# A change to a kernel

A Trainium2 kernel in Tile. Each change is traced through the code before it is run; then its result is given, and at the end why.

## The inputs

From the reference program:

~~~python
D_MODEL = 1024
BATCH = 1
SEQ = 1024
DEPTH = 2
N_A_LAYERS = DEPTH // 2
N_B_LAYERS = DEPTH - N_A_LAYERS
S5_GROUP = 16
S5_GROUPS = D_MODEL // S5_GROUP
S5_STATE = 64
DT_MIN = 0.001
DT_MAX = 0.1
SB_HEADS = 16
SB_HEAD_DIM = D_MODEL // SB_HEADS
Q_BLOCK = 128
D_FF = 4 * D_MODEL
DEEPNORM_ALPHA = (2.0 * DEPTH) ** 0.25
DEEPNORM_BETA = (8.0 * DEPTH) ** -0.25
LN_EPS = 1e-5
kernel_name = "s5_stickbreaking_yoco_deepnorm"
~~~

The reference program's inputs, by name, type and shape:

~~~text
x: float32 [1, 1024, 1024]
s5_w_in: float32 [1, 1024, 1024]
s5_lambda_re: float32 [1, 64, 64]
s5_lambda_im: float32 [1, 64, 64]
s5_b_re: float32 [1, 64, 64, 16]
s5_b_im: float32 [1, 64, 64, 16]
s5_c_re: float32 [1, 64, 16, 64]
s5_c_im: float32 [1, 64, 16, 64]
s5_d: float32 [1, 1024]
s5_log_step: float32 [1, 64]
s5_w_glu: float32 [1, 1024, 1024]
s5_b_glu: float32 [1, 1024]
s5_w_out: float32 [1, 1024, 1024]
sb_w_kv: float32 [1024, 2048]
sb_w_q: float32 [1, 1024, 1024]
sb_w_out: float32 [1, 1024, 1024]
mlp_w1: float32 [2, 1024, 4096]
mlp_b1: float32 [2, 4096]
mlp_w2: float32 [2, 4096, 1024]
mlp_b2: float32 [2, 1024]
ln_mix_g: float32 [2, 1024]
ln_mix_b: float32 [2, 1024]
ln_mlp_g: float32 [2, 1024]
ln_mlp_b: float32 [2, 1024]
~~~

## The kernel

This version passes the check below. Parts that the changes do not touch are left out, as marked.

~~~python
import math
from contextlib import ExitStack
import concourse.bass as bass
import concourse.tile as tile
from concourse import mybir
from concourse.masks import make_identity
from concourse._compat import with_exitstack
F32 = mybir.dt.float32
F32R = mybir.dt.float32r
AF = mybir.ActivationFunctionType
ALU = mybir.AluOpType
PSUM = bass.MemoryType.PSUM
DRAM = bass.MemoryType.DRAM
P = 128
D = 1024
S = 1024
KD = D // P
FF = 4096
NG = 64
NST = 64
GH = 16
T8 = 8
NC = S // T8
HEADS = 16
HD = 64
HF = 512
ALPHA = 4.0 ** 0.25
EPS = 1e-5
LAG = 2
NP = FF // P // 2
CH = 4
TWO_PI = 2.0 * math.pi
# ... lines 33 to 35 left out
MAGIC = 1.5 * 2.0 ** 23
PI_IN = 3.1415925
GELU_C = math.sqrt(2.0 / math.pi)
GELU_A = 0.044715
@with_exitstack
def trunk(ctx, tc, A, out):
    nc = tc.nc
    act, dve, pool, pe, dma = nc.scalar, nc.vector, nc.gpsimd, nc.tensor, nc.sync
    cst = ctx.enter_context(tc.tile_pool(name="cst", bufs=1))
    drp = ctx.enter_context(tc.tile_pool(name="drp", bufs=1, space=DRAM))
    acts = ctx.enter_context(ExitStack())
    actp = acts.enter_context(tc.tile_pool(name="actp", bufs=4))
    def mkpool(st, name, bufs, space=None, side=None):
        kw = {"space": space} if space is not None else {}
        if side:
            kw["side"] = side
        return st.enter_context(tc.tile_pool(name=name, bufs=bufs, reuse_waits="tile", **kw))
    ident = cst.tile([P, P], F32, name="ident")
    make_identity(nc, ident)
    ones = cst.tile([P, 1], F32, name="ones")
    dve.memset(ones, 1.0)
    warm = cst.tile([P, 1], F32, name="warm")
    act.copy(warm, ones)
    nhalf = cst.tile([P, 1], F32, name="nhalf")
    dve.memset(nhalf, -0.5)
    bglu = cst.tile([P, KD], F32, name="bglu")
    b1s = [cst.tile([P, FF // P], F32, name=f"b1_{l}") for l in range(2)]
    def load_biases():
        dma.dma_start(bglu, A["b_glu"])
        for l in range(2):
            dma.dma_start(b1s[l], A["b1"][l])
    x2_d = drp.tile([S, D], F32, name="x2_d")
    x_d = [drp.tile([S, D], F32, name=f"xm{l}_d") for l in range(2)]
    h_d = drp.tile([NP, 7, P, HF], F32, name="h_d")
    v_d = drp.tile([HEADS, KD, P, P], F32R, name="v_d")
    o_d = drp.tile([2, D, S], F32, name="o_d")
    class Act:
        def __init__(self, pl, tag, name):
            self.t = [pl.tile([P, KD // 2, S], F32R, tag=tag, name=f"{name}{q}") for q in range(2)]
        def __getitem__(self, i):
            k = i[1]
            q = (k.start if isinstance(k, slice) else k) // 4
            k = slice(k.start - 4 * q, k.stop - 4 * q) if isinstance(k, slice) else k - 4 * q
            return self.t[q][(i[0], k) + tuple(i[2:])]
    def act_tiles(pl, tag, name):
        return [Act(pl, tag, f"{name}_{x}") for x in "hl"]
    def half(h):
        return slice(h * HF, (h + 1) * HF)
    def tok(t):
        return slice(t * P, (t + 1) * P)
    def dense_fm(ps, w, xa, ks=range(KD), hs=(0, 1)):
        for k in ks:
            wh, wl = w[k]
            for h in hs:
                pe.matmul(ps[h], wh, xa[0][:, k, half(h)], start=(k == 0), stop=False)
            for h in hs:
                pe.matmul(ps[h], wh, xa[1][:, k, half(h)], start=False, stop=False)
            for h in hs:
                pe.matmul(ps[h], wl, xa[0][:, k, half(h)], start=False, stop=(k == KD - 1))
    def dense_tm(ps, xa, t, ws, ks=range(KD)):
        for k in ks:
            wh, wl = ws[k]
            pe.matmul(ps, xa[0][:, k, tok(t)], wh, start=(k == 0), stop=False)
            pe.matmul(ps, xa[0][:, k, tok(t)], wl, start=False, stop=False)
            pe.matmul(ps, xa[1][:, k, tok(t)], wh, start=False, stop=(k == KD - 1))
    def split(hi, lo, src):
        act.copy(hi, src)
        dve.tensor_sub(lo, src, hi)
    def load_w(pl, src, name, cols=D, raw=None, tag="w"):
        out = []
        for c in range(cols // HF):
            t = pl.tile([P, 2, HF], F32R, tag=tag, name=f"w_{name}{c}")
            r = raw
            if r is None:
                r = raws[-1].tile([P, HF], F32, tag="raw", name=f"r_{name}{c}")
                dma.dma_start(r, src[:, c] if len(src.shape) == 3 else src[:, half(c)])
            split(t[:, 0], t[:, 1], r)
            out.append((t[:, 0], t[:, 1]))
        return out
    raws = []
    class Slots:
        def __init__(self, pools):
            self.pools, self.n = pools, 0
        def load(self, src, name):
            return load_w(self.next(), src, name)
        def next(self):
            self.n += 1
            return self.pools[(self.n - 1) % len(self.pools)]
        def of(self, src, name):
            return load_w(self.next(), None, name, HF, src)[0]
    def rows2(w, j, cols):
        return w[2 * j * P:2 * (j + 1) * P, cols].rearrange("(a p) f -> p a f", p=P)
    def flat(ws):
        return sum(ws, [])
    def by_k(w):
        return [tuple(v[:, tok(q)] for v in c) for c in w for q in range(HF // P)]
    def bcast(pl, src, name, tag=None):
        t = pl.tile([P, D], F32, tag=tag or name, name=name)
        dma.dma_start(t, src.to_broadcast([P, D]))
        return t
    class LayerNorm:
        def __init__(self, pl, y, g, b, nm, last=False, dst=None):
            self.pl, self.y, self.g, self.b, self.nm, self.last, self.dst = pl, y, g, b, nm, last, dst
            self.st = pl.tile([P, 2, 6], F32, tag="bnst", name=f"st{nm}", bufs=4)
        def stats(self, *hs):
            for h in hs or (0, 1):
                dve.bn_stats(self.st[:, h], self.y[:, half(h)])
        def center(self):
            pl, y, nm = self.pl, self.y, self.nm
            mv = pl.tile([P, 2], F32, tag="bnmv", name=f"mv{nm}", bufs=4)
            dve.bn_aggr(mv, self.st)
            ve = pl.tile([P, 2], F32, tag="bnve", name=f"ve{nm}", bufs=4)
            dve.tensor_scalar(ve[:, 0:1], mv[:, 1:2], EPS, None, op0=ALU.add)
            dve.tensor_scalar(ve[:, 1:2], mv[:, 0:1], -1.0, None, op0=ALU.mult)
            self.rs = pl.tile([P, 1], F32, tag="bnrs", name=f"rs{nm}", bufs=4)
            pool.tensor_tensor(self.rs, ve[:, 0:1], nhalf, op=ALU.pow)
            for c in self.parts():
                act.activation(y[:, c], y[:, c], AF.Identity, bias=ve[:, 1:2])
        def parts(self):
            return [half(0), half(1)] if self.last else [slice(0, D)]
        def scale(self):
            y = self.y
            for c in self.parts():
                dve.scalar_tensor_tensor(y[:, c], y[:, c], self.rs, self.g[:, c], op0=ALU.mult, op1=ALU.mult)
                dve.tensor_add(y[:, c], y[:, c], self.b[:, c])
                if self.dst is not None:
                    dma.dma_start(self.dst[:, c], y[:, c])
    def transpose(psp, tag, y, kq, nm):
        pt = psp.tile([P, 4, P], F32, tag=tag, name=f"pt{nm}")
        for k in range(4):
            pe.transpose(pt[:, k], y[:, tok(kq * 4 + k)], ident)
        return pt
    def transpose_split(psp, tag, y, t, xa, nm):
        for kq in range(2):
            pt = transpose(psp, tag, y, kq, f"{nm}_{t}{kq}")
            ks = slice(kq * 4, kq * 4 + 4)
            split(xa[0][:, ks, tok(t)], xa[1][:, ks, tok(t)], pt)
    class XOps:
        def __init__(self, pl, nm):
            self.nm, self.t2 = nm, {}
            self.op = {n_: self.two(pl, "act", n_) for n_ in ("B11", "B21", "B22")}
            self.ring = pl.tile([P, 2, 4, HF], F32, tag="act", name=f"{nm}ring")
        def two(self, pl, tag, n_):
            t = pl.tile([P, 2, KD // 2, HF], F32R, tag=tag, name=f"{self.nm}{n_}")
            return t[:, 0], t[:, 1]
        def put(self, psp, tag, n_, src, t):
            pt = psp.tile([P, 4, P], F32, tag=tag, name=f"pt{self.nm}{n_}{t}")
            for k in range(4):
                pe.transpose(pt[:, k], src[:, tok(k)], ident)
            h_, l_ = [v[:, :, tok(t % 4)] for v in self.op[n_]]
            split(h_, l_, pt)
        def first(self, psp, tag, y, t):
            for n_, h in (("B11", 0), ("B21", 1)):
                self.put(psp, tag, n_, y[t][:, half(h)], t)
        def more(self, tp_, tag):
            for n_ in ("T1", "T2", "T3", "T4"):
                self.op[n_] = self.two(tp_, tag, n_)
        def sums(self, y, t):
            a0, a1, b0, b1 = [y[t - 4 * j][:, half(h)] for j in (1, 0) for h in range(2)]
            dve.tensor_sub(a0, a0, b0)
            t2 = self.t2[t] = raws[-1].tile([P, HF], F32, tag="raw", name=f"{self.nm}t2{t}")
            dve.tensor_add(t2, a0, b1)
            dve.tensor_sub(b0, b1, b0)
            dve.tensor_sub(a1, t2, a1)
        def second(self, psp, tag, y, t):
            self.put(psp, tag, "B22", y[t][:, half(1)], t)
        def third(self, psp, tag, y, t):
            self.put(psp, tag, "T1", y[t - 4][:, half(0)], t)
            self.put(psp, tag, "T2", self.t2.pop(t), t)
            self.put(psp, tag, "T3", y[t][:, half(0)], t)
            self.put(psp, tag, "T4", y[t - 4][:, half(1)], t)
    gT = None
    glu, wbs = ExitStack(), ExitStack()
    with ExitStack() as ph:
# ... lines 210 to 215 left out
        NQ = 32
        def small(nm, shape=(P, NQ)):
            return pr.tile(list(shape), F32, tag=nm, name=nm)
        lr, li, ls = small("lr"), small("li"), small("ls")
        x_in = {}
        def load_x(k, h):
            x_in[k, h] = xp.tile([P, HF], F32, tag="xraw", name=f"xr{k}{h}")
            dma.dma_start(x_in[k, h], A["xT"][tok(k), half(h)])
        xs_ = ExitStack()
        xp = mkpool(xs_, "s5x", 6, side="right")
        rws = ExitStack()
        raws.append(mkpool(rws, "s5r", 3, side="right"))
        raw0 = raws[-1].tile([P, HF], F32, tag="raw", name="r_win000")
        dma.dma_start(raw0, A["w_in"][tok(0), half(0)])
        load_x(0, 0)
        for t_, n_ in ((ls, "ls"), (li, "li"), (lr, "lr")):
            dma.dma_start(t_, A[n_])
        load_x(0, 1)
        i32 = sp.tile([32, 32], F32, name="i32")
        dve.tensor_copy(i32, ident[0:32, 0:32])
        dsk = sp.tile([32, NG], F32, name="dsk")
        Dm = [sp.tile([P, 4, P], F32, name=f"Dm{x}") for x in range(1)]
        VTs = [sp.tile([P, 4, T8 + 1, GH], F32, name=f"VT{x}") for x in range(2)]
# ... lines 239 to 247 left out
        pool.tensor_tensor(dt, ec, ls, op=ALU.pow)
# ... lines 249 to 264 left out
        NS = 8
# ... lines 266 to 286 left out
        def cmul(o, a, b, n):
            u, w = t1[:, :n], t2[:, :n]
            dve.tensor_mul(u, a[0], b[0])
            dve.tensor_mul(w, a[1], b[1])
            dve.tensor_sub(o[0], u, w)
            dve.tensor_mul(u, a[0], b[1])
            dve.tensor_mul(w, a[1], b[0])
            dve.tensor_add(o[1], u, w)
        def bcn(x, n):
            return [v.unsqueeze(1).to_broadcast([P, n, NQ]) for v in x]
# ... lines 297 to 325 left out
        X1 = sp.tile([P, 8, 2, NQ], F32, name="X1")
        X2 = sp.tile([P, 8, 2, NQ], F32, name="X2")
        Q1 = sp.tile([P, 9, 2, NQ], F32, name="Q1")
        Q2 = sp.tile([P, 9, 2, NQ], F32, name="Q2")
        M8 = sp.tile([P, 2, NQ], F32, name="M8")
        for dst, srcs in ((X1, (pw[0], pw[1])), (X2, (npwi, pw[0])), (Q1, (pf[0], npfi)), (Q2, (npfi, npfr))):
# ... lines 332 to 334 left out
        TA = [sp.tile([P, 8, NQ], F32, name=f"TA{x}") for x in range(2)]
        TB = [sp.tile([P, 16, NQ], F32, name=f"TB{x}") for x in range(2)]
# ... lines 337 to 344 left out
        u_sb = [up_.tile([P, 32, T8, GH], F32, tag="u", name=f"u{n}") for n in range(2)]
        def load_w_in(n, k, raw=None):
            return load_w(wp, A["w_in"][tok(k), half(n)], f"win{n}{k}", HF, raw)[0]
        def u_mm(ps, w, k, j):
            pe.matmul(ps, xT[0][:, k, tok(j)], w[0], start=(k == 0), stop=False)
            pe.matmul(ps, xT[0][:, k, tok(j)], w[1], start=False, stop=False)
            pe.matmul(ps, xT[1][:, k, tok(j)], w[0], start=False, stop=(k == KD - 1))
        pbs = {}
        def load_bc(n):
            if n not in pbs:
                pbs[n] = sp.tile([P, 4, 4, GH], F32, tag="pb", name=f"pb{n}", bufs=2)
                dma.dma_start(pbs[n], A["s5bc"][n])
        def u_out(n, j, ps):
            act.copy(u_sb[n][:, :, j], ps.rearrange("p (g h) -> p g h", h=GH))
        with ExitStack() as ph2:
            psa = mkpool(ph2, "psa", 8, PSUM)
            ps = [psa.tile([P, HF], F32, tag="u", name=f"pa{j}") for j in range(T8)]
# ... lines 362 to 385 left out
        def outer_tables(i):
# ... lines 387 to 390 left out
            cc = tp.tile(sh, F32, tag="cc", name=f"cc{i}", bufs=1)
            sc = tp.tile(sh, F32, tag="sc", name=f"sc{i}", bufs=1)
            x1 = tp.tile(sh, F32, tag="ox", name=f"ox1{i}", bufs=1)
            x2 = tp.tile(sh, F32, tag="tv", name=f"ox2{i}", bufs=1)
# ... lines 395 to 402 left out
            for hh in range(2):
                r = slice(hh * 64, hh * 64 + 64)
                pair = []
                for tag, src in (("C", cc), ("S", sc)):
                    t_ = tp.tile([P, 4, NC], F32, tag=tag, name=f"{tag}{i}{hh}", bufs=2)
# ... lines 408 to 412 left out
        class Half:
            def __init__(self, n):
                self.n, self.i, self.hh = n, n // 2, n % 2
                self.nm = f"_{n}"
                self.qs = slice(self.i * 4, self.i * 4 + 4)
                self.g0 = 4 * n
            def t(self, tag, shape=(P, 4, NC), bufs=1):
                return tp.tile(list(shape), F32, tag=tag, name=f"{tag}{self.nm}", bufs=bufs)
            def coef(self, tabs, m):
                sh = [P, 4, m, GH]
                return [v[:, 0:m, self.hh, self.qs].rearrange("p m q -> p q m") for v in tabs], sh
            def v_pre(self):
                xx, sh = self.coef((X1, X2), T8)
                self.xx = [v[:, :, ::-1].unsqueeze(3).to_broadcast(sh) for v in xx]
                self.bb = [pbs[self.n][:, x].unsqueeze(2).to_broadcast(sh) for x in (0, 1)]
                self.tv = self.t("tv", sh)
                pool.tensor_mul(self.tv, self.xx[1], self.bb[1])
            def w_pre(self):
                qq, sh = self.coef((Q1, Q2), 9)
                self.qq = [v.unsqueeze(3).to_broadcast(sh) for v in qq]
                self.cc = [pbs[self.n][:, x].unsqueeze(2).to_broadcast(sh) for x in (2, 3)]
                self.tw = self.t("tw", sh)
                pool.tensor_mul(self.tw, self.qq[1], self.cc[1])
            def v_coef(self):
                self.VT = VTs[self.hh]
                v = self.VT[:, :, 0:T8]
                dve.tensor_mul(v, self.xx[0], self.bb[0])
                dve.tensor_add(v, v, self.tv)
            def v_trans(self):
                pv = ps1.tile([P, 4, P], F32, tag="pv", name=f"pv{self.nm}")
                for q in range(4):
                    pe.transpose(pv[:, q], self.VT[:, q, 0:T8].rearrange("p j h -> p (j h)"), ident)
                self.V, self.Vs = self.t("V"), self.t("Vs")
                act.copy(self.V, pv)
                act.copy(self.Vs[:, :, 0:64], pv[:, :, 64:128])
                act.mul(self.Vs[:, :, 64:128], pv[:, :, 0:64], -1.0)
            def w_coef(self):
                WW = self.WW = self.t("WW", (P, 4, 9, GH), 2)
                dve.tensor_mul(WW, self.qq[0], self.cc[0])
                dve.tensor_add(WW, WW, self.tw)
            def skip(self):
                self.di = self.t("di", (32, 4, 32))
                pool.tensor_mul(self.di, i32.unsqueeze(1).to_broadcast([32, 4, 32]),
                                dsk[:, self.g0:self.g0 + 4].unsqueeze(2).to_broadcast([32, 4, 32]))
            def kern(self):
                pk = ps1.tile([32, 4, P], F32, tag="pv", name=f"pk{self.nm}")
                VT, WW = self.VT, self.WW
# ... lines 460 to 471 left out
            def u_trans(self):
                pu = ps1.tile([P, 4, P], F32, tag="pv", name=f"pU{self.nm}")
                for q in range(4):
                    pe.transpose(pu[:, q], u_sb[self.n // 8][:, (self.g0 + q) % 32].rearrange("p j h -> p (j h)"), ident)
                self.U = self.t("U", bufs=2)
                act.copy(self.U, pu)
            def into(self):
                p1 = ps1.tile([P, 4, NC], F32, tag="p12", name=f"p1{self.nm}")
                p2 = ps1.tile([P, 4, NC], F32, tag="p12", name=f"p2{self.nm}")
# ... lines 481 to 485 left out
                R = self.R = self.t("R")
# ... lines 487 to 490 left out
            def scan(self):
                R = self.R
                c = 4 * self.i
                for q in range(4):
                    dve.tensor_tensor_scan(out=R[:, q], data0=M8[:, self.hh, c + q:c + q + 1].to_broadcast([P, NC]),
                                           data1=R[:, q], initial=0.0, op0=ALU.mult, op1=ALU.add)
                self.Rc = self.t("Rc")
                self.Rs = tp.tile([P, 4, NC], F32, tag="v2", name=f"Rs{self.nm}")
                pool.memset(self.Rc[:, :, 0:1], 0.0)
                pool.memset(self.Rs[:, :, 0:1], 0.0)
                pool.tensor_mul(self.Rs[:, :, 1:], R[:, :, 0:NC - 1], self.S[:, :, 0:NC - 1])
                dve.tensor_mul(self.Rc[:, :, 1:], R[:, :, 0:NC - 1], self.C[:, :, 0:NC - 1])
            def y_mm(self):
                py = self.py = ps1.tile([P, T8, 4, GH], F32, tag="py", name=f"py{self.nm}")
                for q in range(4):
                    pe.matmul(py[:, :, q], self.U[:, q], self.D[:, q], start=True, stop=False)
                    pe.matmul(py[:, :, q], self.Rc[:, q], self.WW[:, q, 1:9].rearrange("p m h -> p (m h)"),
                              start=False, stop=False)
                    pe.matmul(py[:, :, q], self.Rs[:, q], self.W2[:, q].rearrange("p m h -> p (m h)"),
                              start=False, stop=True)
                s_ = self.s = self.t("gs", (P, T8, 4, GH))
                act.activation(s_, py, AF.Square)
            def gelu1(self):
                dve.scalar_tensor_tensor(self.s, self.s, 1.0 / GELU_A, self.py, op0=ALU.add, op1=ALU.mult)
                act.activation(self.s, self.s, AF.Tanh, scale=GELU_C * GELU_A)
            def gelu2(self):
                if self.hh == 0:
                    zts[self.i] = self.t("zt", (P, T8, 8, GH), bufs=3)
                f = lambda v: v.rearrange("p j q h -> p j (q h)")
                dve.scalar_tensor_tensor(f(zts[self.i][:, :, 4 * self.hh:4 * self.hh + 4]), f(self.s), 1.0, f(self.py),
                                         op0=ALU.add, op1=ALU.mult)
        def z_out(i):
            for jq in range(2):
                pz = psu.tile([P, 4, NC], F32, tag="u", name=f"pz{i}{jq}")
                for j in range(4):
                    pe.transpose(pz[:, j], zts[i][:, jq * 4 + j].rearrange("p g h -> p (g h)"), ident)
                hi, lo = [v[:, i, half(jq)].rearrange("p (j c) -> p j c", j=4) for v in gT]
                act.mul(hi, pz, 0.5)
                dve.scalar_tensor_tensor(lo, pz, 0.5, hi, op0=ALU.mult, op1=ALU.subtract)
        def stage_b(js):
            for j in js:
                ps = psu.tile([P, HF], F32, tag="u", name=f"pb{j}")
                for k in range(KD):
                    u_mm(ps, w_b[k], k, j)
                    yield
                u_out(1, j, ps)
        wg, pg = {}, {}
        def glu_w(f):
            wg[f] = by_k(wsl.load(A["w_glu"][f], f"glu{f}"))
        def glu_ps(f):
            pl, tag = ((ps1, "p12"), (ps1, "pv"), (ps1, "py"), (psu, "u"))[f % 4]
            pg[f] = [pl.tile([P, HF], F32, tag=tag, name=f"pg{f}{h}") for h in range(2)]
        def glu_ahead():
            for f in range(2):
                glu_ps(f)
                for k in range(KD - 1):
                    dense_fm(pg[f], wg[f], gT, [k])
                    yield
        tabs, zts = {}, {}
        NH = 2 * KD
        NE = 6
        GS = (6, 1, 1, 1, 0), (3, 2, 0, 0, 0)
        FS = (2,1,1,1,1)
        H = [Half(n) for n in range(NH)]
# ... lines 555 to 558 left out
        for n in range(-3, NH + 1):
# ... lines 560 to 563 left out
            def fill(i):
                if n < NE:
                    for _ in range(FS[i]):
                        next(bunits, None)
                elif n >= NH - 1:
                    for _ in range(GS[n - NH + 1][i]):
                        next(gunits, None)
# ... lines 571 to 611 left out
            if n >= NE:
                if zwait:
                    z_out(zwait.pop(0))
            if cur:
                cur.gelu2()
# ... lines 617 to 620 left out
    def proj_ln(ph, wk, load1, xa, xo, xd, y_load, g_src, b_src, nm, y_tiles, ahead, pre={}, kd=0):
        cp = mkpool(ph, f"{nm}c", 1)
# ... lines 623 to 627 left out
        late, nxt, lns = [], [], {}
        def add(t, py, n):
            ys = y_tiles[t][:, half(n)]
            dve.scalar_tensor_tensor(ys, ys, ALPHA, py, op0=ALU.mult, op1=ALU.add)
        def norm(t):
            lns[t] = LayerNorm(cp, y_tiles[t], g, b, f"{nm}{t}", t == 7, xd[tok(t)])
            lns[t].stats()
            lns[t].center()
        def trans():
            if late:
                t = late.pop(0)
                xo.first(pst, "t", y_tiles, t)
        for n in range(2):
            for ts in (range(4), range(4, 8)) if n == 0 else (range(4), (4, 5), (6, 7)):
                pys = {t: pre[t] if n == 0 and t in pre else psy.tile([P, HF], F32, tag="y", name=f"{nm}py{n}{t}")
                       for t in ts}
                if n == 0 or ts[0]:
                    for j in range(KD // 2):
                        for t in ts:
                            k0 = kd if n == 0 and t in pre else 0
                            dense_tm(pys[t], xa, t, wk, range(max(k0, 2 * j), 2 * j + 2))
                        if ts[0] and n == 0:
                            nxt += load1(j)
                        if n == 1:
# ... lines 652 to 659 left out
                    for t in ts if n else ():
                        norm(t)
                    if n and ts[0] == 4:
                        for t in ts:
                            lns[t].scale()
                else:
                    for t in ts:
                        dense_tm(pys[t], xa, t, wk)
                        add(t, pys[t], n)
                        norm(t)
                        lns[t].scale()
                        late.append(t)
                        if len(late) > LAG:
                            trans()
            wk = nxt
        return [lns[t].scale for t in (6, 7)]
    PROD = ("M1", "M5", "M6", "M3", "M7", "M2", "M4")
    XOP = {"M1": "B11", "M5": "T1", "M6": "T2", "M3": "B22", "M7": "T3", "M2": "B21", "M4": "T4"}
    def w1_src(l, p, i, j):
        return A["w1"][l, 2 * p + i][:, half(j)]
    def mlp_up(l, xo, y_tiles, w1, nm, ypool, tpool, tag, wb, uside, rest, down):
# ... lines 681 to 684 left out
        def bank(p, m):
            c = "A" if m in ("M1", "M6", "M7", "M4") else "C" if m in ("M5", "M3") else "B"
            if (p, c) not in banks:
                banks[p, c] = (psA if c == "A" else psX).tile([P, HF], F32, tag="p", name=f"{nm}{c}{p}")
            return banks[p, c]
        def prod(p, m, w):
            ps_, (xh, xl) = bank(p, m), xo.op[XOP[m]]
            first = m in ("M1", "M5", "M2")
            for k, (wh, wl) in enumerate(by_k([w])):
                pe.matmul(ps_, wh, xh[:, k], start=first and k == 0, stop=False, skip_group_check=True)
                pe.matmul(ps_, wh, xl[:, k], start=False, stop=False, skip_group_check=True)
                pe.matmul(ps_, wl, xh[:, k], start=False, stop=k == 3, skip_group_check=True)
        xo.more(tpool, tag)
        raw, sums, tmp, hs = {}, {}, {}, {}
        IJ = ((0, 0), (0, 1), (1, 0), (1, 1))
        def load_raw(p):
            for q, (i, j) in enumerate(IJ):
                raw[p, i, j] = xo.ring[:, p % 2, q]
                dma.dma_start(raw[p, i, j], w1_src(l, p, i, j))
        load_raw(0)
        load_raw(1)
        EA = 4
        kp = []
        def early(q):
            p, m = q // 2, "M1" if q % 2 == 0 else "M2"
            prod(p, m, w1[q])
            if m == "M2":
                if not p % 2:
                    kp.append(wb.tile([P, 2, HF], F32, tag="w", name=f"{nm}kM2{p}"))
                tmp[p, m] = kp[-1][:, p % 2]
                act.copy(tmp[p, m], bank(p, m))
        def w_early(q, pl):
            w1.append(load_w(pl, w1_src(l, q // 2, 0, q % 2), f"{nm}1_{q}", HF)[0])
        early(0)
        xo.third(psX, "p", y_tiles, 4)
        rest[0]()
        w_early(4, wb)
        w_early(5, wb)
        early(1)
        rest[1]()
        xo.third(psX, "p", y_tiles, 5)
        early(2)
        w_early(6, wa)
        early(3)
        w_early(7, wa)
        xo.sums(y_tiles, 6)
        xo.second(psX, "p", y_tiles, 6)
        early(4)
        xo.sums(y_tiles, 7)
        xo.third(psX, "p", y_tiles, 6)
        early(5)
        early(6)
        xo.second(psX, "p", y_tiles, 7)
        xo.third(psX, "p", y_tiles, 7)
        early(7)
        ypool.close()
        down.room()
# ... lines 742 to 745 left out
        def operand(p, m):
# ... lines 747 to 749 left out
            else:
                src = raws[-1].tile([P, HF], F32, tag="raw", name=f"{nm}s{m}{p}")
                if m == "M5":
                    dve.tensor_add(src, r(2, 1), r(2, 2))
                elif m == "M6":
                    dve.scalar_tensor_tensor(src, sums[p, "M5"], -1.0, r(1, 1), op0=ALU.mult, op1=ALU.subtract)
                elif m == "M3":
                    dve.tensor_sub(src, r(1, 2), sums[p, "M6"])
# ... lines 758 to 761 left out
        def keep(p, m):
            t = tmp[p, m] = mp.tile([P, HF], F32, tag="m", name=f"{nm}k{m}{p}")
            act.copy(t, bank(p, m))
        def finish(p, n_, src, sign, i):
            h = hs[p, n_]
            act.activation(h, src, AF.Relu, bias=b1s[l][:, 2 * p + i:2 * p + i + 1], scale=sign)
            act.activation(h, h, AF.Square)
        def h_new(p, n_):
            hs[p, n_] = hp.tile([P, HF], F32, tag="h", name=f"{nm}h{n_}{p}")
            return hs[p, n_]
        def store(p, n_, q):
            pool.dma_start(h_d[p, q], hs[p, n_])
        def add(p, n_, a, b, op=ALU.add):
            dve.tensor_tensor(h_new(p, n_), a, b, op=op)
# ... lines 776 to 786 left out
                def s1():
                    add(p, "s1", hs[p, "A21"], hs[p, "A22"])
                    store(p, "s1", 1)
# ... lines 790 to 798 left out
                def s23():
                    h_new(p, "s2")
                    dve.scalar_tensor_tensor(hs[p, "s2"], hs[p, "s1"], -1.0, hs[p, "A11"], op0=ALU.mult,
                                             op1=ALU.subtract)
                    store(p, "s2", 2)
                    add(p, "s3", hs[p, "A11"], hs[p, "A21"])
                    store(p, "s3", 4)
                def s4():
                    add(p, "s4", hs[p, "A12"], hs[p, "s2"], ALU.subtract)
                    store(p, "s4", 3)
# ... lines 809 to 814 left out
        LA = 2
        NSTEPS = len(steps)
# ... lines 817 to 846 left out
    class Down:
        HQ = {"M1": 0, "M5": 1, "M6": 2, "M3": 3, "M7": 4, "M2": 5, "M4": 6}
        ORDER = ("M1", "M2", "M5", "M6", "M3", "M7", "M4")
        PARTS = ((0, 0), (1, 0), (0, 1), (1, 1))
        def __init__(self, l, nm, xd, wb, last, then=None):
            self.l, self.nm, self.xd, self.wb, self.last, self.then = l, nm, xd, wb, last, then
            self.sl = Slots([wa] * 4 + [wb] * 4)
            self.raw, self.hraw, self.ready = {}, {}, {}
            self.st = ExitStack()
            self.units = [(c, m, p) for c in range(NP // CH) for m in self.ORDER for p in range(c * CH, (c + 1) * CH)]
        def room(self):
            self.pf = mkpool(self.st, f"{self.nm}pf", 4, side="right")
            b2 = mkpool(self.st, f"{self.nm}b", 1, side="right")
            self.b2 = bcast(b2, A["b2"][self.l], f"{self.nm}b2")
        def tile(self, pl, nm_, tag):
            return pl.tile([P, HF], F32, tag=tag, name=f"{self.nm}{nm_}")
        def ahead(self, i, n, ring):
            q, r = divmod(i - 12, 5)
            if 0 <= q < 16:
                xs = self.xd[tok(q // 2), half(q % 2)]
                if r == 0:
                    self.yt = self.tile(self.pf, f"ya{q}", "p")
# ... lines 869 to 886 left out
        def load_raw(self, p, parts, pl=None, to=None):
            for i, n in parts:
                t = to if to is not None else self.tile(pl or self.wr2, f"r{p}{i}{n}", "p" if pl else f"r{i}{n}")
                self.raw[p, i, n] = t
                dma.dma_start(t, A["w2"][self.l, 2 * p + i][:, half(n)])
        def load_h(self, p, m, pl=None, to=None):
            t = self.hraw[p, m] = to if to is not None else self.tile(pl or self.hr, f"h{m}{p}", "p" if pl else "h")
            dma.dma_start(t, h_d[p, self.HQ[m]])
        def prep_h(self, p, m):
            return self.sl.of(self.hraw.pop((p, m)), f"{self.nm}H{m}{p}")
        def prep_w(self, p, m):
            r = lambda i, j: self.raw[p, i - 1, j - 1]
# ... lines 899 to 909 left out
        def bank(self, m, t):
            return self.banks["C" if m in ("M5", "M3", "M2") else "A"][t]
        def unit(self, p, m, ops, ts, first, last):
            (hh, hl), (wh, wl) = ops
            for t in ts:
                ps_ = self.bank(m, t)
                pe.matmul(ps_, hh[:, tok(t)], wh, start=first, stop=False, skip_group_check=True)
                pe.matmul(ps_, hh[:, tok(t)], wl, start=False, stop=False, skip_group_check=True)
                pe.matmul(ps_, hl[:, tok(t)], wh, start=False, stop=last, skip_group_check=True)
        def evict(self, m, t):
            a, n, op = {"M1": (0, 0, ALU.add), "M5": (4, 1, ALU.subtract), "M6": (0, 1, ALU.add),
                        "M3": (0, 1, ALU.add), "M7": (4, 1, ALU.subtract), "M2": (0, 0, ALU.add),
                        "M4": (4, 0, ALU.subtract)}[m]
            ys = self.y[a + t][:, half(n)]
            dve.tensor_tensor(ys, ys, self.bank(m, t), op=op)
        def load_y(self, a, n):
            for t in range(a, a + 4):
                dma.dma_start(self.y[t][:, half(n)], self.xd[tok(t), half(n)])
        def run(self, ph):
            nm, l, then = self.nm, self.l, self.then
            yp = mkpool(ph, f"{nm}y", 8)
            cp = mkpool(ph, f"{nm}c", 1)
            self.hr = mkpool(ph, f"{nm}hr", 3)
            psC = mkpool(ph, f"{nm}pc", 4, PSUM)
            psA = mkpool(ph, f"{nm}pa", 4, PSUM)
            wst = ExitStack()
            self.wr2 = mkpool(wst, f"{nm}wr", CH + 1)
            self.y = [yp.tile([P, D], F32, tag="y", name=f"{nm}y{t}") for t in range(8)]
# ... lines 938 to 940 left out
            later = [lambda: [self.load_raw(p, self.PARTS[2:3]) for p in range(CH)], lambda: self.load_y(4, 1),
                     lambda: [self.load_raw(p, self.PARTS[3:4]) for p in range(CH)], lambda: self.load_y(0, 1),
                     lambda: self.load_y(4, 0)]
            lns, queue, tail = {}, [], []
            gb = []
            def ln(t):
                lns[t] = LayerNorm(cp, self.y[t], gb[0], gb[1], f"{nm}{t}", t == 7, (out if self.last else x2_d)[tok(t)])
            def ln_a(t):
                if t not in lns:
                    ln(t)
                    lns[t].stats()
                lns[t].center()
            def ls(t):
                lns[t].scale()
            def trans(t):
                if then:
                    transpose_split(psC, "p", self.y[t], t, xn, nm)
            LA = 3
            LH = 2
            N = len(units)
            TP = 3
            for i in range(-LA, N):
                if 0 <= i + LA + LH < N and i + LA + LH > CH:
                    self.load_h(units[i + LA + LH][2], units[i + LA + LH][1])
                end = i >= 0 and units[i][2] % CH == CH - 1
                hw = []
                if i + LA < N:
                    c, m, p = units[i + LA]
                    if (p, m) not in ready:
                        hw.append(self.prep_h(p, m))
                        if not end:
                            hw.append(self.prep_w(p, m))
                            ready[p, m] = hw
                    if m == "M4" and c + 1 < NP // CH and not end:
                        self.load_raw(p + CH, self.PARTS)
                elif then and i + LA == N:
                    wst.close()
                    then.begin(ph)
                if then and i + LA >= N:
                    for _ in range(2):
                        then.load(0, then.wv)
# ... lines 982 to 984 left out
                q, fin = p % CH, c == NP // CH - 1
                if i % 2 == 0 and later:
                    later.pop(0)()
                if q == 0 and m in ("M1", "M5", "M2"):
                    pl = psC if m in ("M5", "M2") else psA
                    bk = [pl.tile([P, HF], F32, tag="p", name=f"{nm}{m}{c}{t}") for t in range(4)]
                    if m == "M1":
                        self.banks = {"A": bk}
                    else:
                        self.banks["C"] = bk
                first = q == 0 and m in ("M1", "M5", "M2")
                lst = q == CH - 1
                if fin and m == "M3" and q == 0:
                    gb = [bcast(cp, A[f"lnf{x}"][l], f"{nm}{x}") for x in "gb"]
                if fin and m == "M7" and q == 0:
                    xn = act_tiles(actp, "act", f"{nm}xo") if then else None
                    if then:
                        queue = [[(ln_a, 0)], [(ls, 0)], [(ln_a, 1), (trans, 0)], [(ls, 1)], [(trans, 1)]]
                    else:
                        queue = [[(ln_a, 0)], [(ln_a, 1), (ls, 0)], [(ln_a, 2), (ls, 1)], [(ln_a, 3), (ls, 2)],
                                 [(ls, 3)]]
                if fin and m == "M4" and q >= CH - TP:
                    tail.append((p, m, ready.pop((p, m)), first, lst))
                    if q < CH - 1:
                        continue
                    for t in range(4):
# ... lines 1011 to 1013 left out
                        if then:
                            continue
                        lns[4 + t].stats(0)
                        lns[4 + t].center()
                        if t:
                            lns[3 + t].scale()
                    if not then:
                        lns[7].scale()
                    continue
                self.unit(p, m, ready.pop((p, m)), range(4), first, lst)
                if end:
                    self.evict(m, 0)
                    self.evict(m, 1)
                    if hw:
                        c, m_, p = units[i + LA]
                        hw.append(self.prep_w(p, m_))
                        ready[p, m_] = hw
                        if m_ == "M4" and c + 1 < NP // CH:
                            self.load_raw(p + CH, self.PARTS)
                    self.evict(m, 2)
                    self.evict(m, 3)
                for f, a in queue.pop(0) if queue else ():
                    f(a)
                if fin and m == "M7" and q == CH - 1:
                    for t in range(2 if then else 4, 8):
                        ln(t)
                        if not then:
                            lns[t].stats(1)
            if then:
                for k in range(KD):
                    then.load(0, then.wv)
                then.xa = xn
                then.run(psA, trans, lns, self.sl)
            else:
                wst.close()
            self.st.close()
            return xn
    def w1_ahead(l, w1):
        def one(j):
            w1.append(load_w(wa, w1_src(l, j // 2, 0, j % 2), f"m{l}1_{j}", HF)[0])
        return one
    class VProject:
        def begin(self, ph):
            self.vp = mkpool(ph, "vp", 3)
            self.wv = mkpool(ph, "vw", KD)
            self.ws = [[], []]
        def load(self, n, pl):
            k = len(self.ws[n])
            if k == KD:
                return
            r = raws[-1].tile([P, HF], F32, tag="raw", name=f"r_v{n}{k}")
            dma.dma_start(r, A["w_kv"][tok(k), D + n * HF:D + (n + 1) * HF])
            t = pl.tile([P, 2, HF], F32R, tag="w", name=f"w_v{n}{k}")
            split(t[:, 0], t[:, 1], r)
            self.ws[n].append((t[:, 0], t[:, 1]))
        def out(self, n, t, pv):
            vt = self.vp.tile([P, S], F32R, tag="vt", name=f"vt{n}{t}").rearrange("p (h e) -> p h e", e=P)
            split(vt[:, :, 0:HD], vt[:, :, HD:], pv.rearrange("p (h d) -> p h d", d=HD))
            pool.dma_start(v_d[n * 8:(n + 1) * 8, t].rearrange("h s e -> s h e"), vt)
        def run(self, psA, trans, lns, sl):
            def mm(n, t):
                pv = psA.tile([P, HF], F32, tag="p", name=f"pv{n}{t}")
                dense_tm(pv, self.xa, t, self.ws[n])
                self.out(n, t, pv)
            for t in (2, 3):
                lns[t].stats()
                lns[t].center()
            for t in (2, 3):
                lns[t].scale()
            for t in range(8):
                mm(0, t)
                if t < 4:
                    lns[4 + t].stats()
                    lns[4 + t].center()
                if t < 6:
                    if t > 1:
# ... lines 1090 to 1096 left out
    with ExitStack() as ph:
        with ExitStack() as ph1:
# ... lines 1099 to 1102 left out
            y_tiles = [yp.tile([P, D], F32, tag="y", name=f"y0_{t}") for t in range(8)]
            with ExitStack() as ph2:
                zp = mkpool(ph2, "gz", 2)
                def glu_out(f, ps):
                    for h in range(2):
                        z = zp.tile([P, HF], F32, tag="z", name=f"zg{f}{h}")
                        pool.tensor_add(z, gT[0][:, f, half(h)], gT[1][:, f, half(h)])
                        gt = zp.tile([P, HF], F32, tag="gt", name=f"gt{f}{h}")
                        act.activation(gt, ps[h], AF.Sigmoid, bias=bglu[:, f:f + 1])
                        dve.tensor_mul(gt, gt, z)
                        src = gt.rearrange("p (j c) -> p j c", j=4)
                        hv, lv = [v[:, f].rearrange("p (c j) -> p j c", j=8)[:, 4 * h:4 * h + 4] for v in gg]
                        split(hv, lv, src)
                wo = []
                def ahead(i):
                    if i < KD:
                        glu_w(i)
                    else:
                        wo.append(wsl.load(rows2(A["w_out"], i - KD, half(0)), f"so0{i - KD}"))
# ... lines 1122 to 1133 left out
            def y_load(t):
                dma.dma_start(y_tiles[t], A["x"][tok(t)])
# ... lines 1136 to 1150 left out
    PT = range(2)
    def load_so(j, n):
        w = A["sb_out"]
        if j < 2:
            return load_w(wa, rows2(w, j, half(n)), f"ao{n}{j}")
        return [load_w(qt, w[tok(k), half(n)], f"ao{n}{k}", HF, tag=f"{'kq'[k // 2 % 2]}{'hl'[k % 2]}")[0]
                for k in (2 * j, 2 * j + 1)]
    with ExitStack() as ph:
# ... lines 1159 to 1165 left out
        def load_p(nm, p):
            return by_k(load_w(wa, A[f"w_{nm}"][p], f"{nm}{p}"))
        def project_all():
            seq = [(nm, p) for p in range(KD) for nm in "kq"]
            nxt = vpr.wk0
            for i, (nm, p) in enumerate(seq):
# ... lines 1172 to 1174 left out
                hi, lo = hl = [qt.tile([P, S], F32R, tag=f"{nm}{y}", name=f"{nm}{y}{p}") for y in "hl"]
                for h in range(2):
                    ps = psj.tile([P, HF], F32, tag="j", name=f"pj{nm}{p}{h}")
# ... lines 1178 to 1185 left out
        def stack(p, x):
            r = slice(x * 64, x * 64 + 64)
            out = {}
            for nm, parts in (("kh", "hh"), ("kl", "ll"), ("q", "hl")):
                t_ = qp.tile([P, S], F32R, tag=f"{nm}s{x}", name=f"{nm}s{p}{x}")
                for b_ in range(2):
                    pool.dma_start(t_[b_ * 64:b_ * 64 + 64], prs[p][nm[0]]["hl".index(parts[b_])][r])
                out[nm] = t_
            heads[2 * p + x] = out
        class Step:
            def __init__(self, n):
                self.p, self.x, self.t = n // 16, n // 8 % 2, n % 8
                self.h = n // 8
                self.ns = (self.t + 1) * P
                self.nm = f"{self.h}_{self.t}"
            def scores(self):
                if self.t == 0:
                    self.v = ap_.tile([P, KD, P], F32R, tag="v", name=f"v{self.h}", bufs=2)
# ... lines 1204 to 1208 left out
                be = self.be = ap_.tile([P, S], F32, tag="be", name=f"be{self.nm}", bufs=3)
                qq = self.qq = ap_.tile([P, S], F32, tag="qq", name=f"qq{self.nm}", bufs=3)
                for s0 in range(0, ns, HF):
                    s1 = min(ns, s0 + HF)
                    pz = pss.tile([P, HF], F32, tag="z", name=f"pz{self.nm}{s0}")[:, :s1 - s0]
# ... lines 1214 to 1220 left out
            def weights(self):
                ns, be, qq = self.ns, self.be, self.qq
                rev = qq[:, 0:ns][:, ::-1]
                dve.tensor_tensor_scan(out=rev, data0=rev, data1=rev, initial=1.0, op0=ALU.mult, op1=ALU.bypass)
                dve.tensor_mul(be[:, 0:ns - 1], be[:, 0:ns - 1], qq[:, 1:ns])
            def trans(self):
                t, e = self.t, self.t % 2
                if e == 0:
                    self.w = [tw.tile([P, KD, 2, P], F32R, tag=f"wT{y}", name=f"wT{y}{self.nm}") for y in "hl"]
                else:
                    self.w = ST[8 * self.h + t - 1].w
                for s0 in range(0, t + 1, 4):
                    nb = min(4, t + 1 - s0)
                    pt = pst.tile([P, 4, P], F32, tag="t", name=f"pt{self.nm}{s0}")
                    for b_ in range(nb):
                        pe.transpose(pt[:, b_], self.be[:, tok(s0 + b_)], ident)
                    split(*[w_[:, s0:s0 + nb, e] for w_ in self.w], pt[:, :nb])
            def out(self):
                tp_, v = self.t // 2, self.v
                wh, wl = self.w
                po = pso.tile([P, 2, P], F32, tag="o", name=f"po{self.nm}")
# ... lines 1242 to 1248 left out
                ob = tw.tile([P, 2 * P], F32, tag="ob", name=f"ob{self.nm}")
# ... lines 1250 to 1255 left out
        UN = 4 * KD + 1
        for _ in range(UN):
            next(units)
        NSTEP = 8 * HEADS
        ST = [Step(n) for n in range(NSTEP)]
        UE = 6
# ... lines 1262 to 1270 left out
        def load_o(k, h):
            z, z2 = [raws[-1].tile([P, HF], F32, tag="raw", name=f"ol{k}{h}{b_}") for b_ in range(2)]
            for b_, z_ in enumerate((z, z2)):
                dma.dma_start(z_, o_d[b_, tok(k), half(h)])
            dve.tensor_add(z, z, z2)
            split(oT[0][:, k, half(h)], oT[1][:, k, half(h)], z)
        def out_ahead():
            for t in PT:
                pre[t] = psj.tile([P, HF], F32, tag="j", name=f"aopy0{t}")
# ... lines 1280 to 1309 left out
    with ExitStack() as ph:
# ... lines 1311 to 1313 left out
        with ExitStack() as ph2:
# ... lines 1315 to 1319 left out
            y_tiles = [yp.tile([P, D], F32, tag="y", name=f"y2_{t}") for t in range(8)]
            def y_load2(t):
                dma.dma_start(y_tiles[t], x2_d[tok(t)])
# ... lines 1323 to 1335 left out
def _layout(inp):
# ... lines 1337 to 1344 left out
    def fm(w):
        n = w.shape[1] // P
        return c(w.reshape(KD, P, n, P).transpose(2, 1, 0, 3).reshape(n, P, KD * P))
# ... lines 1348 to 1361 left out
    def compact(a):
        return c(a.reshape(KD, 2, 4, NST).transpose(1, 3, 0, 2).reshape(P, 32))
# ... lines 1364 to 1366 left out
    r["d"] = c(np.tile(f["s5_d"][0].reshape(NG, GH).T, (2, 1)))
# ... lines 1368 to 1373 left out
def kernel(**inputs):
# ... lines 1375 to 1380 left out
    for k, a in arrays.items():
        feed[f"in_{k}"] = a
        aps[k] = nc.dram_tensor(f"in_{k}", a.shape, mybir.dt.from_np(a.dtype), kind="ExternalInput").ap()
    out = nc.dram_tensor("out_0", (S, D), F32, kind="ExternalOutput").ap()
# ... lines 1385 to 1389 left out
~~~

## The check

Each version is built for the chip and then run in the instruction-level simulator with its race detector on. The run must end, and the outputs must be finite and agree with the reference within bounds. A version can fail by a data race, a semaphore race, a deadlock, NaN or inf, wrong values, a read of memory that it has not written, or a refusal by the build. The simulator fills memory that was never written with NaN and refuses most reads of bytes that still belong to an earlier tile. Tile gives a tile its slot at its first write; tiles of one tag take their slots in the order in which the code first writes them, while other ready work may be reordered; a deadlock over slots is found when the kernel is built.

## Change 1, to the kernel above

~~~diff
--- before.py
+++ after.py
@@ -134,9 +134,10 @@
         dma.dma_start(t, src.to_broadcast([P, D]))
         return t
     class LayerNorm:
-        def __init__(self, pl, y, g, b, nm, last=False, dst=None):
+        def __init__(self, pl, y, g, b, nm, last=False, dst=None, gp=None):
             self.pl, self.y, self.g, self.b, self.nm, self.last, self.dst = pl, y, g, b, nm, last, dst
-            self.st = pl.tile([P, 2, 6], F32, tag="bnst", name=f"st{nm}", bufs=4)
+            self.gp = gp
+            self.st = pl.tile([P, 2, 6], F32, tag="bnst", name=f"st{nm}", bufs=8)
         def stats(self, *hs):
             for h in hs or (0, 1):
                 dve.bn_stats(self.st[:, h], self.y[:, half(h)])
@@ -155,7 +156,16 @@
             return [half(0), half(1)] if self.last else [slice(0, D)]
         def scale(self):
             y = self.y
-            for c in self.parts():
+            for h in range(2) if self.gp else ():
+                c = half(h)
+                dve.scalar_tensor_tensor(y[:, c], y[:, c], self.rs, self.gp[h], op0=ALU.mult, op1=ALU.mult)
+                if self.last:
+                    dve.tensor_add(y[:, c], y[:, c], self.b[:, c])
+                    dma.dma_start(self.dst[:, c], y[:, c])
+            if self.gp and not self.last:
+                pool.tensor_add(y, y, self.b)
+                dma.dma_start(self.dst, y)
+            for c in self.parts() if not self.gp else ():
                 dve.scalar_tensor_tensor(y[:, c], y[:, c], self.rs, self.g[:, c], op0=ALU.mult, op1=ALU.mult)
                 dve.tensor_add(y[:, c], y[:, c], self.b[:, c])
                 if self.dst is not None:
@@ -716,14 +726,14 @@
         def w_early(q, pl):
             w1.append(load_w(pl, w1_src(l, q // 2, 0, q % 2), f"{nm}1_{q}", HF)[0])
         early(0)
+        early(1)
         xo.third(psX, "p", y_tiles, 4)
         rest[0]()
         w_early(4, wb)
         w_early(5, wb)
-        early(1)
         rest[1]()
+        early(2)
         xo.third(psX, "p", y_tiles, 5)
-        early(2)
         w_early(6, wa)
         early(3)
         w_early(7, wa)
@@ -942,9 +952,10 @@
                      lambda: [self.load_raw(p, self.PARTS[3:4]) for p in range(CH)], lambda: self.load_y(0, 1),
                      lambda: self.load_y(4, 0)]
             lns, queue, tail = {}, [], []
-            gb = []
+            gb, gp = [], None
             def ln(t):
-                lns[t] = LayerNorm(cp, self.y[t], gb[0], gb[1], f"{nm}{t}", t == 7, (out if self.last else x2_d)[tok(t)])
+                lns[t] = LayerNorm(cp, self.y[t], gb[0], gb[1], f"{nm}{t}", t == 7,
+                                   (out if self.last else x2_d)[tok(t)], gp)
             def ln_a(t):
                 if t not in lns:
                     ln(t)
@@ -1001,7 +1012,10 @@
                     if then:
                         queue = [[(ln_a, 0)], [(ls, 0)], [(ln_a, 1), (trans, 0)], [(ls, 1)], [(trans, 1)]]
                     else:
-                        queue = [[(ln_a, 0)], [(ln_a, 1), (ls, 0)], [(ln_a, 2), (ls, 1)], [(ln_a, 3), (ls, 2)],
+                        gp = [psC.tile([P, HF], F32, tag="p", name=f"{nm}g{h}") for h in range(2)]
+                        for h in range(2):
+                            act.copy(gp[h], gb[0][:, half(h)])
+                        queue = [[(ln_a, 0)], [(ls, 0)], [(ln_a, 1)], [(ls, 1)], [(ln_a, 2)], [(ls, 2)], [(ln_a, 3)],
                                  [(ls, 3)]]
                 if fin and m == "M4" and q >= CH - TP:
                     tail.append((p, m, ready.pop((p, m)), first, lst))
@@ -1015,6 +1029,8 @@
                             continue
                         lns[4 + t].stats(0)
                         lns[4 + t].center()
+                        for f, a in queue.pop(0) if queue else ():
+                            f(a)
                         if t:
                             lns[3 + t].scale()
                     if not then:
~~~

### Trace

1. Hunks in order.
   - (a) `LayerNorm.__init__` takes `gp=None`. Tag `bnst` goes from 4 to 8 slots of `[P, 2, 6]` F32, 48 B per partition each.
   - (b) `scale` gains a path that reads gamma from `self.gp[h]`. For `t != 7` it adds beta on GpSimd and stores whole rows.
   - (c) In `mlp_up`, `early(1)` moves before `xo.third(..., 4)`, and `early(2)` before `xo.third(..., 5)`. This touches tag `w` of `wb`, tag `p` of `psA` and `psX`, and `w1[1]`, `w1[2]`.
   - (d) `Down.run` gets `gp = None`, and `ln` passes it on.
   - (e) Without `then`, two `psC` tiles are made and filled by `act.copy`. The queue grows from 5 entries to 8.
   - (f) The tail loop pops one queue entry per `t`.

2. Name binding in (b) and (d). `gp` is local to `run`: first `gb, gp = [], None`, later `gp = [...]`. The nested `ln` reads the binding at call time. The first `ln` in the no-`then` case comes from `ln_a(0)`, popped after the M7 `q == 0` unit, so the list is already set. With `then`, and in `proj_ln`, `gp` stays None. The first `for` then walks `()`, the `if` is false, and the third loop is the old code.

3. Slots for `gp`. `psC` has 4 slots and `psA` has 4, one 2 KiB bank each, and `[P, HF]` F32 is 2048 B. In the last chunk `ORDER` is M1, M2, M5, M6, M3, M7, M4. Bank "C" serves M5, M3 and M2; "A" serves the rest. The last four `psC` tiles are allocated at M5 and reused by M3. The M3 unit with `q == 3` runs `self.evict("M3", 0..3)`, the last readers. M7 `q == 0` comes after that, so `gp[0]` and `gp[1]` take two freed slots. Could anything want `psC` afterwards? `q == 0 and m in ("M1", "M5", "M2")` no longer occurs in this chunk, and `trans` does nothing without `then`. Slot demand is met.

4. Contents of `gp`. `act.copy(gp[h], gb[0][:, half(h)])` fills all 512 columns. `gb` is assigned at M3 `q == 0`, one product earlier, by `bcast`, whose DMA writes the whole `[P, D]` tile. The write is 4-byte fp32 from ScalarE to PSUM, which is legal. Halves 0 and 1 match `c = half(h)`.

5. Operand legality in `scale`. `dve.scalar_tensor_tensor(y[:, c], y[:, c], self.rs, self.gp[h], ...)` has one SBUF tensor, one PSUM tensor and a pointer scalar in SBUF. The Trainium skill's PSUM page allows at most one PSUM tensor input on VectorE, and there is exactly one. Output and `in0` are the same SBUF range, elementwise. `pool.tensor_add(y, y, self.b)` is all SBUF, so the rule that GpSimd cannot touch PSUM is not met. Does the GpSimd add start before both DVE halves land? It reads the whole `y`, so Tile records a dependency on both writers, and the row DMA depends on the add. For `t == 7` each half gets multiply, add and DMA, covering 0..511 and 512..1023. Every output row is stored once.

6. Bank conflicts. While DVE reads the `gp` banks, PE writes M7 and M4 into `psA` banks. ACT writes `gp` once; DVE reads follow through Tile's dependency. Two live tiles never share a bank. Nothing unordered remains on these banks.

7. Queue trips without `then`. Pops follow ordinary units:
   - M7 `q=0`: `ln_a 0`
   - M7 `q=1`: `ls 0`
   - M7 `q=2`: `ln_a 1`
   - M7 `q=3`: `ls 1`, followed by `ln(4..7)` with `stats(1)`
   - M4 `q=0`: `ln_a 2`, because `CH - TP = 1` sends `q >= 1` to the tail

   Three entries remain: `ls 2`, `ln_a 3`, `ls 3`. The tail at `q == 3` then runs:
   - `t=0`: center 4, `ls 2`
   - `t=1`: center 5, `ln_a 3`, scale 4
   - `t=2`: center 6, `ls 3`, scale 5
   - `t=3`: center 7, empty queue, scale 6

   After the loop comes scale 7. Every row block is centred and scaled exactly once, and `ls` always follows its `ln_a`.

8. Data ready for those trips. `evict` puts M1, M2, M6 and M3 into `y[0..3]`, all done before M7. M7 goes to half 1 of `y[4..7]`, evicted in the `if end` block before the `stats(1)` calls. M4 goes to half 0, handled in tail lines partly left out (1011 to 1013), before `stats(0)` as in the unchanged order. The new pop reuses names `f` and `a`, and no printed tail line reads them later.

9. Statistics slots. First writes of `bnst` now run st0, st1, st4, st5, st6, st7, st2, st3. With 4 slots, six tiles would precede st2 while st4 to st7 remain live until the tail, which would stall st2. With 8 slots all eight fit without reuse. `bnrs` keeps 4, and centres run 0, 1, 2, 4, 5, 3, 6, 7:
   - The fifth (5) follows scale 0.
   - The sixth (3) follows scale 1.
   - The seventh (6) follows `ls 2` at tail `t=0`.
   - The eighth (7) follows scale 4 at tail `t=1`.

   `bnmv` and `bnve` end their use within `center`, so four slots suffice. All reuse waits point backward in program order.

10. The moved `early(1)`. It runs M2 with `w1[1]` and `B21`. `early(0)` already requires `B11`, and `first` writes `B11` and `B21` together for each `t`. Between the new and old positions, `third` writes only `T1` to `T4`, `rest[0]` and `rest[1]` scale y tiles, and `w_early` appends 4 and 5. None writes `B21` or `w1[1]`. `w_early(4, wb)` appending index 4 shows that indices 0 to 3 already exist. The products are the same.

11. PSUM tags after the move. `psX` now sees B0 and then the four `third` tiles. B0 is read by `act.copy(tmp[p, m], bank(p, m))` at once and then free. `early(2)` takes the second `psA` tile from "A", still in order p = 0, 1, 2, 3. Its operand `B11` is not written by `third(5)`. No slot is asked for before an earlier holder is done.

12. Tag `w` of `wb`. First writes were w4, w5, kM20, ..., kM22; now kM20, w4, w5, ..., kM22. Could the longer-lived kM20 block w4? The same three tiles (kM20, w4, w5) are live together in either order, and `Slots([wa] * 4 + [wb] * 4)` does not depend on which came first. Slots are handed from a free pool, and the number of free slots after `early(7)` is unchanged. In layer 0 kM20 itself waits only on earlier weights whose matmuls precede `early(0)`. `operand` is partly left out and was not traced; no printed line gives a cycle. `raw` tiles keep their order, since neither `early` call loads one.

13. ACT order after the move. `act.copy` of M2 p=0 waits for PE's `early(1)`, which needs nothing from `third(4)` or `w_early(4)`. The ACT splits behind it therefore cannot hold it up in a circle. `w_early(6, wa)` and `w_early(7, wa)` still come after `early(0)` and `early(1)`.

14. Space grows by four 48 B tiles per `LayerNorm` pool before padding. The total cannot be formed from the printed lines, and the growth is small.

15. Weighing. No certain fault was found. The riskiest new access is DVE's read of `gp[h]` in recycled `psC` banks, closed by `self.evict(m, 3)` for M3 preceding the M7 `q == 0` allocation and by `act.copy(gp[h], ...)` filling it. Leftover risks are the `wb` reorder and SBUF room. The forecast is that the version passes.

Verdict before the run: it passes the check (chance of passing: 84 in 100).

### Result

The version passed the check. It also gave the right result on a Trainium2 chip.

## Why change 1 passed

A near version deadlocked:

~~~text
DeadlockException: Deadlock detected!
Tile std12_21913 (needed by I-21914, InstBNStats from kernel.py::143) is waiting for a slot of tag 'bnst' of pool 'd1c' (bufs=4); all of that tag's slots are held by std14_21886, std15_21888, std16_21890, std17_21892.
If the tiles on a line above must be live at the same time, raise bufs= for their tag or give some of them another tag.
  line 1401, in kernel: with tile.TileContext(nc) as tc:
~~~

From that version to this one:

~~~diff
--- before.py
+++ after.py
@@ -138,5 +138,5 @@
             self.pl, self.y, self.g, self.b, self.nm, self.last, self.dst = pl, y, g, b, nm, last, dst
             self.gp = gp
-            self.st = pl.tile([P, 2, 6], F32, tag="bnst", name=f"st{nm}", bufs=4)
+            self.st = pl.tile([P, 2, 6], F32, tag="bnst", name=f"st{nm}", bufs=8)
         def stats(self, *hs):
             for h in hs or (0, 1):
~~~

The easiest place to break is the number of `bnst` slots in the last `Down.run`. At the end of product M7, `for t in range(2 if then else 4, 8):` builds tiles 4 to 7 and writes them with `lns[t].stats(1)`. Each stays live until the tail runs `lns[4 + t].stats(0)` and `lns[4 + t].center()`. The longer queue leaves `(ln_a, 2)` and `(ln_a, 3)` to be popped after that point. The first writes therefore run 0, 1, 4, 5, 6, 7, 2, 3, and the write for tile 2 comes while four tiles are held.

With `bufs=8` all eight tiles have a slot of their own. The near version kept `bufs=4`. Its message says `std12_21913`, needed by an `InstBNStats`, waits for a slot held by `std14_21886`, `std15_21888`, `std16_21890` and `std17_21892`: tile 2 behind tiles 4 to 7. Center 4, which would free a slot, comes in the tail, after the tile 2 statistics in code order.

The rule comes from the message and the check's text: a tag's tiles are first written in code order while other ready work may be reordered, so a slot that is freed only by code that itself waits for the blocked first write is a deadlock at build. The kernel before the change popped `(ln_a, 3)` at M7 `q == 3`, before the four tiles were made.

The trace in hindsight. Step 9 decided it: it listed the first writes in the right order and said four slots would stall st2, which is what the near version's message shows. Its words "stall st2" understate a build deadlock, yet the cause is the same. Its recount of `bnrs` holds: each of tiles 5, 3, 6 and 7 follows a scale that frees a slot.

Step 11 is incomplete in "`psX` now sees B0 and then the four `third` tiles": `early(0)` is M1, `early(1)` is M2, and with `xo.third(psX, "p", y_tiles, 5)` after `early(2)`, eight `third` tiles follow before the next B bank in `early(3)`. The finding there stands. Step 10 is wrong to place `rest[1]` between the new and old positions of `early(1)`: in the old code `rest[1]()` already came after `early(1)`. Its conclusion is not affected.

Step 12 left `operand` untraced, and the tail evictions in step 8 rested on left-out lines; the pass settles both, and the space doubt of step 14.

To carry over. When a change delays work in a queue past the point where other tiles of the same tag are first written, list the first writes in code order with the line that frees each slot, and compare the number held at once with `bufs`.
